# A change to a kernel

A Trainium2 kernel in raw Bass. Each change is traced through the code before it is run; then its result is given, and at the end why.

## The inputs

From the reference program:

~~~python
D_MODEL = 2048
BATCH = 1
SEQ = 1024
DEPTH = 1
DEC_BATCH = 1
DEC_SEQ = 64
PAST_LEN = 2048
CHUNK = 64
QBLK = 128
EPS = 1e-6
NEG = -1e30
H_A = 8
KV_A = 2
D_A = 128
G_A = H_A // KV_A
H_IDX = 16
D_IDX = 64
TOPK_MAX = 256
H_B = 16
KV_B = 2
D_B = 64
G_B = H_B // KV_B
WINDOW = 128
N_BUCKETS = 32
MAX_DIST = 128
W_A = H_A * D_A
W_B = H_B * D_B
SPLITS = (W_A, KV_A * D_A, KV_A * D_A, H_IDX * D_IDX, H_IDX, D_IDX, W_A,
          W_B, KV_B * D_B, KV_B * D_B, W_B, D_MODEL, D_MODEL)
P_TOTAL = sum(SPLITS)
_OFFS = tuple(sum(SPLITS[:i + 1]) for i in range(len(SPLITS) - 1))
kernel_name = "hybrid_dsa_swa_sink_stream_step"
_drawn_inputs = setup_inputs
def setup_inputs(seed: int = 0) -> dict:
    key = jax.random.key(seed)
    ks = jax.random.split(key, 16)
    f32 = jnp.float32
    def nrm(k, shape, scale):
        return jax.random.normal(k, shape, f32) * scale
    wbuf = min(WINDOW, PAST_LEN)
    return {
        "x_prompt": nrm(ks[0], (BATCH, SEQ, D_MODEL), 1.0),
        "x_sample": nrm(ks[1], (DEC_BATCH, DEC_SEQ, D_MODEL), 1.0),
        "cache_a_k": nrm(ks[2], (DEPTH, DEC_BATCH, PAST_LEN, KV_A, D_A), 1.0),
        "cache_a_v": nrm(ks[3], (DEPTH, DEC_BATCH, PAST_LEN, KV_A, D_A), 1.0),
        "cache_a_kidx": nrm(ks[4], (DEPTH, DEC_BATCH, PAST_LEN, D_IDX), 1.0),
        "cache_b_k": nrm(ks[5], (DEPTH, DEC_BATCH, wbuf, KV_B, D_B), 1.0),
        "cache_b_v": nrm(ks[6], (DEPTH, DEC_BATCH, wbuf, KV_B, D_B), 1.0),
        "rel_bias": nrm(ks[7], (N_BUCKETS, H_A + H_B), 0.5),
        "norm_g": 1.0 + nrm(ks[8], (DEPTH, D_MODEL), 0.02),
        "w_in": nrm(ks[9], (DEPTH, D_MODEL, P_TOTAL), D_MODEL ** -0.5),
        "sinks": nrm(ks[10], (DEPTH, H_B), 0.5),
        "w_br_a": nrm(ks[11], (DEPTH, W_A, D_MODEL), W_A ** -0.5),
        "w_br_b": nrm(ks[12], (DEPTH, W_B, D_MODEL), W_B ** -0.5),
        "w_out": nrm(ks[13], (DEPTH, D_MODEL, D_MODEL), D_MODEL ** -0.5),
        "final_g": 1.0 + nrm(ks[14], (D_MODEL,), 0.02),
    }
def setup_inputs(seed=0):
    import zlib
    import numpy as np
    out = dict(_drawn_inputs(seed))
    spreads = {}
    factors = {'norm_g': 2.853, 'sinks': 64.0, 'final_g': 7.739}
    for name, (base, spread) in spreads.items():
        noise = np.random.default_rng([zlib.crc32(name.encode()), seed]).standard_normal(out[name].shape)
        drawn = base * np.exp(spread * noise) if base else spread * noise
        out[name] = __import__('jax').numpy.asarray(drawn.astype(out[name].dtype))
    for name, factor in factors.items():
        out[name] = (out[name] * factor).astype(out[name].dtype)
    return out
~~~

## The kernel

This version passes the check below. Parts that the changes do not touch are left out, as marked.

~~~python
from contextlib import ExitStack
import numpy as np
import concourse.bass as bass
from concourse import mybir
F32 = mybir.dt.float32
F32R = mybir.dt.float32r
BF16 = mybir.dt.bfloat16
ALU = mybir.AluOpType
ACT = mybir.ActivationFunctionType
AX = mybir.AxisListType
P = 128
D = 2048
SEQ, DEC, PAST = 1024, 64, 2048
T = SEQ + DEC
KT = D // P
NB = SEQ // P
CHUNK, WINDOW = 64, 128
H_A, KV_A, D_A = 8, 2, 128
H_I, D_I = 16, 64
H_B, KV_B, D_B = 16, 2, 64
TOPK = 256
KEYS_S = PAST + DEC
# ... lines 23 to 27 left out
NEAR = 2 * P
# ... lines 29 to 78 left out
def normalise(nc, s, x_prompt, x_sample, norm_g, w_in):
    ps = s.ps
    RING = 3
    with Phase(nc) as ctx:
        def sb(name, shape, dt=F32):
            return ctx.enter_context(nc.sbuf_tensor(name, shape, dt))
        rows = sb("x_rows", [P, RING, D])
# ... lines 86 to 205 left out
def project(nc, s, w_in, cache_kidx, rel_bias, one_hot, cache_b_k, cache_b_v, outs):
    ps, pT = s.ps, s.pT
# ... lines 208 to 237 left out
    def score_steps(b):
        heads = H_I if b < NB else H_I // 2
        return [(h, c, w) for h in range(heads) for c, w in widths(b)]
    first_step, at = {}, 0
# ... lines 242 to 244 left out
    blocks = list(first_step)
    def steps_at(b, tile, tiles, k):
        steps, at, places = score_steps(b), tile * KT + k, tiles * KT
        return [(first_step[b] + j, *steps[j]) for j in range(len(steps) * at // places,
                                                              len(steps) * (at + 1) // places)]
    with Phase(nc) as ctx:
        def sb(name, shape, dt=F32):
            return ctx.enter_context(nc.sbuf_tensor(name, shape, dt))
# ... lines 253 to 263 left out
        kv = score[:, 0:6 * P].rearrange("p (k t) -> p k t", k=6)
# ... lines 265 to 370 left out
        def _(act):
# ... lines 372 to 402 left out
            def store_block(i, load_next=True):
# ... lines 404 to 407 left out
                rows = bass.ds(i * P, P)
                for dst, col, width in ((outs["p_a_k"][0, 0, rows], 0, 2 * P), (outs["p_a_v"][0, 0, rows], 2 * P, 2 * P)):
                    act.dma_start(dst.rearrange("p k d -> p (k d)"), kv_nat[:, col:col + width]).then_inc(kv_stored, 16)
                act.dma_start(s.v_b[rows, :], kv_nat[:, 5 * P:6 * P]).then_inc(kv_stored, 16)
            split_hi(1)
            evacuate(0, 0, "copy", lambda r: pT[WI:WI + M0, :], None, None, M0)
            for what, x in numbered():
# ... lines 415 to 440 left out
                elif what == "bias line":
                    act.wait_ge(mask_made, len(blocks))
                    load_kv(SEQ, DEC)
                elif what == "turn the sample":
# ... lines 445 to 447 left out
                    for dst, col, width in ((outs["s_a_k"][0, 0], 0, 2 * P), (outs["s_a_v"][0, 0], 2 * P, 2 * P),
                                            (outs["s_b_k"][0, 0, CHUNK:WINDOW], 4 * P, P),
                                            (outs["s_b_v"][0, 0, CHUNK:WINDOW], 5 * P, P)):
                        act.dma_start(dst.rearrange("p k d -> p (k d)"), kv_nat[0:DEC, col:col + width]).then_inc(
                            kv_stored, 16)
                    act.dma_start(s.v_b[SEQ:T, :], kv_nat[0:DEC, 5 * P:6 * P]).then_inc(kv_stored, 16)
                    act.wait_ge(line_out, 2)
                    for heads, src in ((slice(0, H_A), line_a), (slice(H_A, H_A + H_B), line[H_A:H_A + H_B, :])):
                        act.dma_start(s.lines[heads], src.unsqueeze(1).to_broadcast([src.shape[0], P, RELS])).then_inc(
# ... lines 457 to 460 left out
        def _(pe):
# ... lines 462 to 493 left out
            for what, x in numbered():
# ... lines 495 to 502 left out
                elif what == "bias line":
                    pe.wait_ge(consts_in, 32)
                    pe.matmul(ps[0:H_A + H_B, 7, 0:RELS], table, hot, start=True, stop=True).then_inc(line_done, 1)
# ... lines 506 to 515 left out
                elif what == "sample keys" and x < 2:
                    pe.wait_ge(scratch_in, 16 * (2 + 4 * len(blocks[:-1]) + 2 * (x + 1)))
# ... lines 518 to 525 left out
                elif what == "scores":
                    pe.wait_ge(kidx_ready, 4 if x == NB else 1)
                    pe.wait_ge(q_ready, blocks.index(x) + 1)
        @block.vector
        def _(dve):
# ... lines 531 to 537 left out
            def copy_block(m, rows):
                dve.wait_ge(kv_turned, m + 1)
                dve.tensor_copy(kv_nat[0:rows, 0:4 * P], ps[0:rows, 6, :])
                dve.tensor_copy(kv_nat[0:rows, 4 * P:6 * P], ps[0:rows, 7, 0:2 * P]).then_inc(kv_copied, 1)
            for what, x in numbered():
                if what == "natural":
# ... lines 544 to 548 left out
                    dve.tensor_copy(nat[0:DEC, NB, :], ps[0:DEC, 7, 3 * M0:4 * M0]).then_inc(nat_copied, 1)
                    dve.wait_ge(nat_copied, 3)
                    scale = H_I ** -0.5
# ... lines 552 to 554 left out
                    dve.tensor_scalar(wi_s[DEC:P, :], by_pair[:, 1, :], scale, None, ALU.mult).then_inc(nat_copied, 1)
# ... lines 556 to 562 left out
                elif what == "sample keys":
# ... lines 564 to 566 left out
                    if x < 2:
# ... lines 568 to 570 left out
                        split_keys(slice(x * SEQ, (x + 1) * SEQ), src, 2 + x).then_inc(kidx_ready, 1)
                    else:
                        dve.wait_ge(scratch_in, 16 * fills)
                        split_keys(slice(PAST, KEYS_S), scratch[:, 0:DEC], 4).then_inc(kidx_ready, 1)
                        dve.wait_ge(kidx_ready, 4)
                        dve.sem_inc(scratch_used, 1)
                elif what == "scores":
# ... lines 578 to 598 left out
                    for k, (h, c, w) in enumerate(score_steps(b)):
                        n = first_step[b] + k
                        dve.wait_ge(relu_done, n + 1)
                        if h == 0:
                            if k == 0 and b > blocks[0]:
                                dve.wait_ge(mask_made, blocks.index(b))
# ... lines 605 to 617 left out
                    else:
                        half = KEYS_S // 2
                        for g in range(2):
                            dve.tensor_copy(scratch[0:DEC, :], score[DEC:P, g * half:(g + 1) * half]).then_inc(
# ... lines 622 to 640 left out
                elif what == "bias line":
                    dve.wait_ge(line_done, 1)
                    dve.tensor_copy(line, ps[0:H_A + H_B, 7, 0:RELS]).then_inc(line_out, 1)
                    dve.wait_ge(line_out, 1)
                    dve.sem_inc(kv_copied, 1)
                    dve.tensor_scalar(line_a, line[0:H_A, :], line[0:H_A, 0:1], None, ALU.subtract).then_inc(line_out, 1)
                elif what == "turn the sample":
                    dve.wait_ge(mask_out, 16 * len(blocks))
# ... lines 649 to 664 left out
def shifted_lines(s, first, rows, head_step, heads, width):
    return bass.AP(s.lines.tensor, first * P * RELS + P - 1,
                   [[RELS - 1, rows], [head_step * P * RELS, heads], [1, width]])
def attend_a(nc, s, sample, values, cache_k=None, own_values=None, rel_bias=None):
    ps, pT = s.ps, s.pT
    W = KEYS_S if sample else SEQ
    KB_N = -(-W // P)
    PER = 2 if sample else 4
    R = DEC if sample else P
    NEAR_W = P + DEC if sample else NEAR
    SLOTS = 1 if sample else 2
    RING = 4
    AHEAD = RING - 1
# ... lines 678 to 692 left out
    with Phase(nc) as ctx:
        def sb(name, shape, dt=F32):
            return ctx.enter_context(nc.sbuf_tensor(f"{name}_{tag}", shape, dt))
        k_raw = sb("k_raw", [P, PAST // P, KV_A * D_A] if sample else [P, KV_A, SEQ])
# ... lines 697 to 699 left out
        v_raw = sb("v_raw", [P, KB_N, KV_A * D_A])
        v_hi = sb("v_hi", [P, KB_N, KV_A * D_A], F32R)
        v_lo = sb("v_lo", [P, KB_N, KV_A * D_A], F32R)
        near = sb("near", [P, 2 * PER, NEAR_W])
        near_hi = sb("near_hi", [P, 2 * PER, NEAR_W], F32R)
        near_lo = sb("near_lo", [P, 2 * PER, NEAR_W], F32R)
        far = sb("far", [P, 2 * PER])
        mask = sb("mask", [P, SLOTS, W], BF16)
        q_raw = sb("q_raw", [P, SLOTS, H_A * R])
        q_hi = sb("q_hi", [P, SLOTS, H_A * R], F32R)
        q_lo = sb("q_lo", [P, SLOTS, H_A * R], F32R)
        prob = sb("prob", [P, RING, W])
        chunk_max = sb("chunk_max", [P, RING, 8])
        neg_max, total, inverse = (sb(name, [P, RING]) for name in ("neg_max", "total", "inverse"))
        pt_hi = sb("pt_hi", [P, PT_SLOTS, KB_N, PER * P], F32R)
# ... lines 715 to 724 stand in the diff
        q_in, mask_in = (q_in0, q_in1), (mask_in0, mask_in1)
        k_in = semaphores(nc, ctx, *[f"k_in{k}_{tag}" for k in range(PAST // 512 if sample else 2)])
        table_in = semaphores(nc, ctx, f"table_in0_{tag}", f"table_in1_{tag}")
        block = ctx.block()
        def pool_scales(n):
            return n % 4 != 3
        def scale_probs(engine, n):
            probs = prob[:, n % RING, 0:width[units[n][0]]]
            engine.tensor_scalar(probs, probs, inverse[:, n % RING:n % RING + 1], None, ALU.mult).then_inc(
                scaled_pool if pool_scales(n) else scaled_dve, 1)
        def first_of(b):
# ... lines 736 to 741 stand in the diff
            def load_keys(part):
                sp.dma_start(k_raw[:, :, key_parts[part]], pT[KA:KA + KV_A * D_A, key_parts[part]].rearrange(
                    "(k p) t -> p k t", p=P)).then_inc(k_in[part], 16)
            def load_cached(c):
                sp.dma_start(k_raw[:, 4 * c:4 * c + 4, :], cache_k[0, 0, 512 * c:512 * (c + 1)].rearrange(
                    "(b p) k d -> p b (k d)", p=P)).then_inc(k_in[c], 16)
            def load_far(rows, src):
                sp.dma_start(far[rows, :], src, allow_slow_non_contiguous=True).then_inc(far_in, 16)
            def load_q(b):
                slot = b % SLOTS
                if b >= 2 and not sample:
                    sp.wait_ge(q_made, b - 1)
                    sp.wait_ge(logits_done, first_chunk[first_of(b - 1)])
                sp.dma_start(q_raw[:, slot, :].rearrange("p (h t) -> p h t", h=H_A),
                             pT[QA:QA + H_A * D_A, b * P:b * P + R].rearrange("(h p) t -> p h t", p=P)).then_inc(q_in[slot], 16)
                if sample:
                    for half in range(2):
                        sp.dma_start(mask[DEC * half:DEC * (half + 1), 0, :], s.masks[SEQ:T, :]).then_inc(mask_in[0], 16)
                elif b >= 2:
                    sp.dma_start(mask[:, slot, 0:width[b]], s.masks[b * P:(b + 1) * P, 0:width[b]]).then_inc(mask_in[slot], 16)
            if sample:
# ... lines 763 to 765 left out
                for half in range(2):
                    rows = slice(DEC * half, DEC * (half + 1))
                    sp.dma_start(near[rows, :, :], shifted_lines(s, half, DEC, 2, H_A // 2, NEAR_W)).then_inc(
# ... lines 769 to 771 left out
                sp.dma_start(k_own[:, :, :], pT[KA:KA + KV_A * D_A, SEQ:T].rearrange("(k p) t -> p k t", p=P)).then_inc(
# ... lines 773 to 776 left out
            else:
                load_keys(0)
                load_q(0)
                for part, heads in enumerate(table_parts):
                    sp.dma_start(near[:, heads, :], shifted_lines(s, heads.start, P, 1, PER, NEAR_W)).then_inc(
# ... lines 782 to 785 left out
            sp.dma_start(v_raw[:, 0:W // P, :], values.rearrange("(b p) k d -> p b (k d)", p=P)).then_inc(v_in, 16)
            if sample:
                sp.dma_start(v_raw[0:DEC, KB_N - 1, :], own_values.rearrange("p k d -> p (k d)")).then_inc(v_in, 16)
            def load_z(g):
                b, kv = qblocks[g // 2], g % 2
# ... lines 791 to 798 left out
            for g in range(groups):
                b, kv = qblocks[g // 2], g % 2
                if kv == 1 and b + 2 in qblocks:
                    load_q(b + 2)
                sp.wait_ge(u_made, g + 1)
                row = kv * (H_A // KV_A) * D_A
# ... lines 805 to 809 left out
                sp.wait_ge(u_stored[k], 16 * (groups // 2))
        @block.gpsimd
        def _(pool):
            if not sample:
                pool.memset(mask[:, 0:2, 0:NEAR], 0.0).then_inc(masks_set, 1)
# ... lines 815 to 834 stand in the diff
        @block.scalar
        def _(act):
            def q_hi_of(b):
                i = qblocks.index(b)
                act.wait_ge(q_in[b % SLOTS], 16 * (i // 2 + 1))
                if i >= 2:
# ... lines 841 to 852 stand in the diff
                act.activation(prob[:, n % RING, 0:w], prob[:, n % RING, 0:w], ACT.Exp, bias=neg_max[:, n % RING:n % RING + 1],
                               accum_out=total[:, n % RING:n % RING + 1]).then_inc(exp_done, 1)
            def turned_hi(n):
                g, col = n // PER, (n % PER) * P
                if g >= PT_SLOTS and n % PER == 0:
                    act.wait_ge(pv_done, g - PT_SLOTS + 1)
                for j, (k0, count) in enumerate(banks(n)):
                    t = first_bank[n] + j
                    r = P if (k0 + count) * P <= W else W % P
                    act.wait_ge(turned, t + 1)
                    act.copy(pt_hi[0:r, n // PER % PT_SLOTS, k0:k0 + count, col:col + P],
                             ps[0:r, 3 + t % 3, 0:count * P].rearrange("p (k c) -> p k c", c=P)).then_inc(pt_hi_made, 1)
            if sample:
                for i in range(n_kT):
                    kv, k0 = i % 2, 512 * (i // 2)
                    act.wait_ge(kT_done, i + 1)
                    act.copy(k_hi[:, kv, k0:k0 + 512], ps[:, i % 6, :]).then_inc(k_hi_made, 1)
                    if i == 1:
                        q_hi_of(NB)
                act.wait_ge(own_k_in, 16)
                act.copy(k_hi[:, :, PAST:W], k_own[:, :, :]).then_inc(k_hi_made, 1)
                for half in range(2):
                    act.wait_ge(table_in[half], 16)
                act.copy(near_hi[:, :, :], near[:, :, :]).then_inc(near_hi_made, 1)
            else:
                act.wait_ge(k_in[0], 16)
                act.copy(k_hi[:, :, key_parts[0]], k_raw[:, :, key_parts[0]]).then_inc(k_hi_made, 1)
                q_hi_of(0)
                for part, heads in enumerate(table_parts):
                    act.wait_ge(table_in[part], 16)
                    act.copy(near_hi[:, heads, :], near[:, heads, :]).then_inc(near_hi_made, 1)
# ... lines 884 to 894 stand in the diff
                    q_hi_of(b + 1)
# ... lines 896 to 901 stand in the diff
                i = qblocks.index(b)
                dve.wait_ge(q_hi_made, i + 1)
                dve.scalar_tensor_tensor(out=q_lo[:, b % SLOTS, :], in0=q_raw[:, b % SLOTS, :], scalar=D_A ** -0.5,
                                         in1=q_hi[:, b % SLOTS, :].bitcast(F32), op0=ALU.mult,
                                         op1=ALU.subtract).then_inc(q_made, 1)
            def k_lo_of(part):
                cols = key_parts[part]
                dve.wait_ge(k_hi_made, part + 1)
                dve.tensor_tensor(k_lo[:, :, cols], k_raw[:, :, cols], k_hi[:, :, cols].bitcast(F32),
                                  ALU.subtract).then_inc(k_made, 1)
            def near_lo_of(part, heads):
                dve.wait_ge(near_hi_made, part + 1)
                dve.tensor_tensor(near_lo[:, heads, :], near[:, heads, :], near_hi[:, heads, :].bitcast(F32),
                                  ALU.subtract).then_inc(table_made, 1)
# ... lines 916 to 933 left out
            def turned_lo(n):
                col = (n % PER) * P
                for j, (k0, count) in enumerate(banks(n)):
# ... lines 937 to 939 left out
                    dve.tensor_tensor(pt_lo[0:r, n // PER % PT_SLOTS, k0:k0 + count, col:col + P],
                                      ps[0:r, 3 + t % 3, 0:count * P].rearrange("p (k c) -> p k c", c=P),
                                      pt_hi[0:r, n // PER % PT_SLOTS, k0:k0 + count, col:col + P].bitcast(F32),
                                      ALU.subtract).then_inc(pt_made, 1)
# ... lines 944 to 950 left out
            if sample:
                for i in range(n_kT):
                    kv, k0 = i % 2, 512 * (i // 2)
                    dve.wait_ge(k_hi_made, i + 1)
                    dve.tensor_tensor(k_lo[:, kv, k0:k0 + 512], ps[:, i % 6, :],
                                      k_hi[:, kv, k0:k0 + 512].bitcast(F32), ALU.subtract).then_inc(k_made, 1)
                    if i == 1:
                        q_lo_of(NB)
                dve.wait_ge(k_hi_made, n_kT + 1)
                dve.tensor_tensor(k_lo[:, :, PAST:W], k_own[:, :, :], k_hi[:, :, PAST:W].bitcast(F32),
                                  ALU.subtract).then_inc(k_made, 1)
# ... lines 962 to 967 left out
            dve.wait_ge(far_in, 32 if sample else 16)
# ... lines 969 to 987 left out
        def _(pe):
            if sample:
                for i in range(n_kT):
                    if i % 2 == 0:
                        pe.wait_ge(k_in[i // 2], 16)
                    kv, k0 = i % 2, 4 * (i // 2)
                    if i >= 6:
                        pe.wait_ge(k_made, i - 5)
# ... lines 996 to 998 left out
                    last.then_inc(kT_done, 1)
                pe.wait_ge(k_made, n_kT + 1)
                pe.wait_ge(mask_in[0], 32)
                pe.wait_ge(table_made, 1)
            else:
                pe.wait_ge(masks_set, 2)
            def logits(n):
                b, u = units[n]
                kv, slot, w_all = u // PER, b % SLOTS, width[b]
                if not sample and n in (0, first_of(2)):
                    pe.wait_ge(k_made, 1 if n == 0 else 2)
                if not sample and n in (0, PER):
                    pe.wait_ge(table_made, n // PER + 1)
                if u == 0:
                    pe.wait_ge(q_made, qblocks.index(b) + 1)
# ... lines 1014 to 1031 left out
            def turn(n):
                pe.wait_ge(scaled_pool if pool_scales(n) else scaled_dve,
                           sum(pool_scales(m) == pool_scales(n) for m in range(n + 1)))
                for j, (k0, count) in enumerate(banks(n)):
# ... lines 1036 to 1038 left out
                    for k in range(count):
                        c0 = (k0 + k) * P
                        r = min(P, W - c0)
                        last = pe.transpose(ps[0:r, 3 + t % 3, k * P:(k + 1) * P], prob[:, n % RING, c0:c0 + r],
                                            s.ident[:, :])
                    last.then_inc(turned, 1)
            def meet_values(g):
# ... lines 1046 to 1053 stand in the diff
                for k in range(blocks_):
                    r = min(P, W - k * P)
                    for v_, p_ in ((v_hi, pt_hi), (v_hi, pt_lo), (v_lo, pt_hi)):
                        last = pe.matmul(ps[:, 6 + g % 2, 0:PER * P], v_[0:r, k, kv * D_A:(kv + 1) * D_A],
                                         p_[0:r, g % PT_SLOTS, k, :], start=k == 0 and v_ is v_hi and p_ is pt_hi,
                                         stop=k == blocks_ - 1 and v_ is v_lo)
                last.then_inc(pv_done, 1)
            for n in range(AHEAD):
                logits(n)
            for n in range(len(units)):
                if n + AHEAD < len(units):
                    logits(n + AHEAD)
                if n >= PER and n % PER == PT_SLOTS - 1:
# ... lines 1067 to 1069 left out
def attend_b(nc, s, sinks, cache_k, cache_v):
    ps, pT = s.ps, s.pT
    units = [(b, u) for b in range(NB) for u in range(4)] + [(NB, u) for u in range(2)]
    W_S = WINDOW + DEC
    RING = 3
    AHEAD = RING - 1
    table_heads = [slice(h, h + 4) for h in range(0, H_B, 4)]
# ... lines 1077 to 1079 left out
    with Phase(nc) as ctx:
        def sb(name, shape, dt=F32):
            return ctx.enter_context(nc.sbuf_tensor("b_" + name, shape, dt))
        k_raw = sb("k_raw", [P, KV_B, T])
        k_hi = sb("k_hi", [P, KV_B, T], F32R)
        k_lo = sb("k_lo", [P, KV_B, T], F32R)
        c_raw = sb("cache_raw", [P, KV_B, 2, D_B])
        ks_hi = sb("ks_hi", [P, KV_B, W_S], F32R)
        ks_lo = sb("ks_lo", [P, KV_B, W_S], F32R)
        v_raw = sb("v_raw", [P, NB + 2, P])
        v_hi = sb("v_hi", [P, NB + 2, P], F32R)
        v_lo = sb("v_lo", [P, NB + 2, P], F32R)
        tab = sb("tab", [P, H_B, NEAR])
# ... lines 1093 to 1114 left out
        table_in = semaphores(nc, ctx, *[f"b_table_in{k}" for k in range(len(table_heads))])
# ... lines 1116 to 1133 left out
        def _(sp):
            def load_q(b):
                r = block_rows(b)
                if b >= 2:
                    sp.wait_ge(q_made, Q_PARTS * (b - 1))
                src = pT[QB:QB + H_B * D_B, b * P:b * P + r].rearrange("(h d) t -> d h t", d=D_B)
                for half in range(2):
                    sp.dma_start(q_raw[D_B * half:D_B * (half + 1), b % 2, 0:H_B * r].rearrange("p (h t) -> p h t", h=H_B),
                                 src).then_inc(q_in[b % 2], 16)
            def load_keys(part):
                for half in range(2):
# ... lines 1145 to 1163 stand in the diff
            def rows_of(n):
                b, u = units[n]
                heads = 8 if b == NB else 4
                return slice(u * heads * D_B, (u + 1) * heads * D_B), slice(b * P, b * P + block_rows(b)), heads
            def load_z(n):
                if n >= 2:
                    sp.wait_ge(u_made, n - 1)
                rows, tok, heads = rows_of(n)
                kv = kv_of(n)
                part = z[D_B * kv:D_B * (kv + 1), n % 2, :].rearrange("p (h t) -> p h t", h=heads)
                sp.dma_start(part, pT[ZB:ZB + H_B * D_B, tok][rows, :].rearrange("(h d) t -> d h t", d=D_B)).then_inc(
# ... lines 1175 to 1180 stand in the diff
                    load_q(b + 2)
                if n == TABLE_AT - 4:
                    sp.wait_ge(table_made, len(table_heads))
                    for half in range(2):
                        sp.dma_start(tab_s[DEC * half:DEC * (half + 1), :, :],
                                     shifted_lines(s, H_A + half, DEC, 2, H_B // 2, W_S)).then_inc(sample_table_in, 16)
# ... lines 1187 to 1189 left out
        def _(pool):
            def q_lo_of(b, parts):
                w = H_B * block_rows(b) // Q_PARTS
                pool.wait_ge(q_hi_made, b + 1)
                for k in parts:
                    low = q_pair[D_B:P, b % 2, k * w:(k + 1) * w]
                    pool.tensor_tensor(low, q_raw[D_B:P, b % 2, k * w:(k + 1) * w], low.bitcast(F32),
                                       ALU.subtract).then_inc(q_made, 1)
                    pool.wait_ge(q_made, Q_PARTS * b + k + 1)
            def mask_corners(part):
                heads = table_heads[part]
                pool.wait_ge(table_in[part], 16)
                pool.memset(tab[0:CHUNK, heads, NEAR - CHUNK:NEAR], NEG_R)
                pool.memset(tab[CHUNK:P, heads, 0:CHUNK], NEG_R).then_inc(tab_ready, 1)
                pool.wait_ge(tab_ready, part + 1)
            mask_corners(0)
            q_lo_of(0, [0, 1])
# ... lines 1207 to 1218 stand in the diff
                pool.wait_ge(inv_made, n + 1)
# ... lines 1220 to 1225 stand in the diff
        @block.scalar
        def _(act):
            def q_hi_of(b):
                act.wait_ge(q_in[b % 2], 32 * (b // 2 + 1))
                if b >= 2:
                    act.wait_ge(logits_done, first_of(b - 1))
                w = H_B * block_rows(b)
                act.copy(q_pair[:, b % 2, 0:w], q_raw[:, b % 2, 0:w]).then_inc(q_hi_made, 1)
            def exps(n):
                w = shape(n)[0]
                act.wait_ge(max_made, n + 1)
                if n >= RING:
                    act.wait_ge(turned, first_turn[n - RING + 1])
                for k in range(4):
                    act.activation(prob[:, n % RING, k, 0:w], ps[:, 2 * (n % 2) + k // 2, (k % 2) * w:(k % 2 + 1) * w],
                                   ACT.Exp, bias=small[:, n % RING, 2, k:k + 1], accum_out=small[:, n % RING, 5, k:k + 1])
                act.activation(small[:, n % RING, 4, :], small[:, n % RING, 3, :], ACT.Exp).then_inc(exp_done, 1)
            def turned_hi(n):
                if n >= 2:
                    act.wait_ge(pv_done, n - 1)
                for j, (_, r, _) in enumerate(shape(n)[1]):
                    t = first_turn[n] + j
                    act.wait_ge(turned, t + 1)
                    act.copy(pt_hi[0:r, n % 2, j, :], ps[0:r, 4 + t % 2, :]).then_inc(pt_hi_made, 1)
            def k_hi_of(part):
                act.wait_ge(k_in[part], 32)
                act.activation(k_hi[:, :, key_parts[part]], k_raw[:, :, key_parts[part]], ACT.Copy,
                               scale=D_B ** -0.5).then_inc(k_hi_made, 1)
            k_hi_of(0)
            q_hi_of(0)
            for part, heads in enumerate(table_heads):
# ... lines 1257 to 1276 stand in the diff
                turned_hi(n)
                if n + AHEAD < len(units):
                    exps(n + AHEAD)
                if u == 2 and b + 2 <= NB:
                    q_hi_of(b + 2)
        @block.vector
        def _(dve):
# ... lines 1284 to 1311 left out
            def turned_lo(n):
                for j, (_, r, _) in enumerate(shape(n)[1]):
                    t = first_turn[n] + j
                    dve.wait_ge(pt_hi_made, t + 1)
                    dve.tensor_tensor(pt_lo[0:r, n % 2, j, :], ps[0:r, 4 + t % 2, :],
                                      pt_hi[0:r, n % 2, j, :].bitcast(F32), ALU.subtract).then_inc(pt_made, 1)
            def gate(n):
                b, u = units[n]
                rows = slice(D_B * kv_of(n), D_B * (kv_of(n) + 1))
                h0, heads = (0, 8) if b == NB else (4 * (u % 2), 4)
                dve.wait_ge(pv_done, n + 1)
                dve.wait_ge(z_in[n % 2], 16 * (n // 2 + 1))
                dve.tensor_tensor(s.u_b[rows, h0:h0 + heads, b * P:b * P + block_rows(b)],
                                  ps[rows, 6 + n % 2, :].rearrange("p (h t) -> p h t", h=heads),
                                  z[rows, n % 2, :].rearrange("p (h t) -> p h t", h=heads), ALU.mult).then_inc(u_made, 1)
            def key_lo(lo, keys, hi):
                return dve.scalar_tensor_tensor(out=lo, in0=keys, scalar=D_B ** -0.5, in1=hi.bitcast(F32),
                                                op0=ALU.mult, op1=ALU.subtract)
            def k_lo_of(part):
                cols = key_parts[part]
                dve.wait_ge(k_hi_made, part + 1)
                key_lo(k_lo[:, :, cols], k_raw[:, :, cols], k_hi[:, :, cols]).then_inc(k_made, 1)
            k_lo_of(0)
            for part, heads in enumerate(table_heads):
                dve.wait_ge(table_hi, part + 1)
                dve.tensor_tensor(tab_lo[:, heads, :], tab[:, heads, :], tab_hi[:, heads, :].bitcast(F32),
                                  ALU.subtract).then_inc(table_made, 1)
# ... lines 1339 to 1351 stand in the diff
                                      ALU.subtract).then_inc(table_made, 1)
                if n + 1 < len(units):
                    invert_sums(n + 1)
                if n + AHEAD < len(units):
                    maxima(n + AHEAD)
                turned_lo(n)
# ... lines 1358 to 1361 left out
        def _(pe):
            def logits(n):
                b, u = units[n]
                w, kblocks, t0 = shape(n)
                kv = kv_of(n)
                pe.wait_ge(q_made, Q_PARTS * b + (2 * u + 2 if b == NB else u + 1))
                if n in (0, 8):
                    pe.wait_ge(k_made, 1 if n == 0 else 2)
                if n < len(table_heads):
# ... lines 1371 to 1377 stand in the diff
                    bank = ps[:, 2 * (n % 2) + half, :]
                    h = 4 * u + 2 * half
                    for part in ((tab_s_hi, tab_s_lo) if b == NB else (tab_hi, tab_lo)):
                        pe.matmul(bank[:, 0:2 * w], s.ident_r[:, :], part[:, h:h + 2, t0:t0 + w],
                                  start=part in (tab_hi, tab_s_hi), stop=False)
                    for k in range(2):
                        for k_, ks_ in ((k_hi, ks_hi), (k_lo, ks_lo)):
                            keys = ks_[:, kv, :] if b == NB else k_[:, kv, (b + 1) * P - w:(b + 1) * P]
# ... lines 1386 to 1388 left out
            def turn(n):
                pe.wait_ge(p_made, n + 1)
                for j, (_, r, c0) in enumerate(shape(n)[1]):
# ... lines 1392 to 1394 left out
                    for k in range(4):
                        last = pe.transpose(ps[0:r, 4 + t % 2, k * P:(k + 1) * P], prob[:, n % RING, k, c0:c0 + r],
                                            s.ident[:, :])
                    last.then_inc(turned, 1)
            def meet_values(n):
# ... lines 1400 to 1405 stand in the diff
                kblocks = shape(n)[1]
                for j, (row, r, _) in enumerate(kblocks):
                    for v_, p_ in ((v_hi, pt_hi), (v_hi, pt_lo), (v_lo, pt_hi)):
                        last = pe.matmul(ps[:, 6 + n % 2, :], v_[0:r, row, :], p_[0:r, n % 2, j, :],
                                         start=j == 0 and v_ is v_hi and p_ is pt_hi,
                                         stop=j == len(kblocks) - 1 and v_ is v_lo)
                last.then_inc(pv_done, 1)
            for n in range(AHEAD):
# ... lines 1414 to 1420 stand in the diff
                if n + AHEAD < len(units):
                    logits(n + AHEAD)
                turn(n)
                if n:
                    meet_values(n - 1)
            meet_values(len(units) - 1)
def merge(nc, s, w_br_a, w_br_b):
    ps = s.ps
    TILES = D // P
    with Phase(nc) as ctx:
        def sb(name, shape, dt=F32):
            return ctx.enter_context(nc.sbuf_tensor(name, shape, dt))
# ... lines 1433 to 1446 left out
        def _(sp):
            def load_w(n, q, first=False):
# ... lines 1449 to 1451 left out
                if q < 2:
                    for kv in range(KV_B):
                        row = (kv * (H_B // KV_B) + first_k) * D_B
                        sp.dma_start(s.w_raw[D_B * kv:D_B * (kv + 1), q, :, :], w_br_b[
                            0, row:row + KQ * D_B, cols].rearrange("(k d) c -> d k c", d=D_B)).then_inc(w_in_q[q], 16)
# ... lines 1457 to 1482 left out
        def _(pool):
            def split_lo(n):
                for q in range(QUARTERS):
                    pool.wait_ge(hi_made, n * 4 + (q + 1))
                    pool.tensor_tensor(s.w_lo[:, q, :, :], s.w_raw[:, q, :, :], s.w_hi[:, q, :, :].bitcast(F32),
                                       ALU.subtract).then_inc(lo_made, 1)
# ... lines 1489 to 1492 left out
        def _(act):
            def split_hi(n, first=False):
                for q in range(QUARTERS):
# ... lines 1496 to 1499 left out
                    act.copy(s.w_hi[:, q, :, :], s.w_raw[:, q, :, :]).then_inc(hi_made, 1)
# ... lines 1501 to 1503 left out
            for k in range(KB_T):
                act.copy(u_hi[:, k, :], s.u_b[:, k, :]).then_inc(u_hi_made, 1)
                if k == 0:
                    split_hi(0, first=True)
            for i in range(PAIRS):
                act.wait_ge(g_in[i % 2], 16 * (i // 2 + 1))
                act.copy(u_hi[:, KB_T + 2 * i:KB_T + 2 * i + 2, :], gates[:, i % 2, :, :]).then_inc(u_hi_made, 1)
# ... lines 1511 to 1520 left out
        def _(dve):
            for k in range(KB_T):
                dve.wait_ge(u_hi_made, k + 1)
                dve.tensor_tensor(u_lo[:, k, :], s.u_b[:, k, :], u_hi[:, k, :].bitcast(F32), ALU.subtract).then_inc(
                    u_made, 1)
            for i in range(PAIRS):
                tiles = slice(KB_T + 2 * i, KB_T + 2 * i + 2)
                dve.wait_ge(u_hi_made, KB_T + i + 1)
                dve.tensor_tensor(u_lo[:, tiles, :], gates[:, i % 2, :, :], u_hi[:, tiles, :].bitcast(F32),
                                  ALU.subtract).then_inc(u_made, 1)
# ... lines 1531 to 1577 left out
def output(nc, s, w_out, x_prompt, x_sample, final_g, y_prompt, y_sample):
    ps = s.ps
# ... lines 1580 to 1591 left out
    with Phase(nc) as ctx:
        def sb(name, shape, dt=F32):
            return ctx.enter_context(nc.sbuf_tensor(name, shape, dt))
# ... lines 1595 to 1654 left out
        def _(pool):
            pool.memset(ssq[:, :, :], 1.0).then_inc(ssq_clear, 1)
            with pool.Fori(0, 2 * STEPS // KT) as e:
                for k in range(KT):
                    pool.wait_ge(hi_made, e * KT + (k + 1))
                    pool.tensor_tensor(s.w_lo[:, k % 4, :, :], s.w_raw[:, k % 4, :, :],
                                       s.w_hi[:, k % 4, :, :].bitcast(F32), ALU.subtract).then_inc(lo_made, 1)
        @block.scalar
        def _(act):
            def split_hi(k, visit, used=None):
# ... lines 1665 to 1667 left out
                act.copy(s.w_hi[:, k % 4, :, :], s.w_raw[:, k % 4, :, :]).then_inc(hi_made, 1)
            def split_m(half, k):
# ... lines 1670 to 1673 left out
                act.copy(m_hi[:, k, 0:w], m_raw[:, k % 2, 0:w]).then_inc(m_hi_made, 1)
# ... lines 1675 to 1805 left out
        s.ps = ctx.enter_context(nc.psum_tensor("banks", [P, 8, 512], F32))
# ... lines 1807 to 1852 left out
~~~

## The check

Each version is built for the chip and then run in the instruction-level simulator with its race detector on. The run must end, and the outputs must be finite and agree with the reference within bounds. A version can fail by a data race, a semaphore race, a deadlock, NaN or inf, wrong values, a read of memory that it has not written, or a refusal by the build. The simulator fills memory that was never written with NaN and refuses most reads of bytes that still belong to an earlier tile.

## Change 1, to the kernel above

~~~diff
--- before.py
+++ after.py
@@ -715,10 +715,10 @@
         pt_lo = sb("pt_lo", [P, PT_SLOTS, KB_N, PER * P], F32R)
         z = sb("z", [P, 2, PER * P])
         u_out = sb("u_out", [P, 2, PER * P])
-        (own_k_in, v_in, far_in, kT_done, k_hi_made, k_made, v_made, near_hi_made, table_made, q_in0, q_in1, q_hi_made, q_made, mask_in0, mask_in1,
+        (own_k_in, v_in, far_in, kT_done, k_hi_made, k_made, v_hi_made, v_made, near_hi_made, table_made, q_in0, q_in1, q_hi_made, q_made, mask_in0, mask_in1,
          logits_done, chunk_out, max_made, exp_done, inv_made, scaled_pool, scaled_dve, turned, pt_hi_made, pt_made, pv_done, z_in0,
          z_in1, u_made, u_stored0, u_stored1, masks_set) = semaphores(nc, ctx, *[f"{x}_{tag}" for x in (
-             "own_k_in", "v_in", "far_in", "kT_done", "k_hi_made", "k_made", "v_made", "near_hi_made", "table_made", "q_in0", "q_in1", "q_hi_made",
+             "own_k_in", "v_in", "far_in", "kT_done", "k_hi_made", "k_made", "v_hi_made", "v_made", "near_hi_made", "table_made", "q_in0", "q_in1", "q_hi_made",
              "q_made", "mask_in0", "mask_in1", "logits_done", "chunk_out", "max_made", "exp_done", "inv_made", "scaled_pool", "scaled_dve", "turned",
              "pt_hi_made", "pt_made", "pv_done", "z_in0", "z_in1", "u_made", "u_stored0", "u_stored1", "masks_set")])
         z_in, u_stored = (z_in0, z_in1), (u_stored0, u_stored1)
@@ -736,6 +736,9 @@
             return qblocks.index(b) * 2 * PER
         n_kT = 2 * (PAST // 512)
         key_parts = (slice(0, NEAR), slice(NEAR, SEQ))
+        value_parts = (slice(0, W // P),) if sample else [slice(k, k + 2) for k in range(0, NB, 2)]
+        values_at = [0, 7, 19, 35]
+        units_of_part = [2 * PER * k for k in range(0, NB, 2)]
         table_parts = (slice(0, PER), slice(PER, 2 * PER))
         @block.sync
         def _(sp):
@@ -815,20 +818,19 @@
                 pool.wait_ge(masks_set, 1)
                 pool.memset(mask[0:CHUNK, 0, P - CHUNK:P], NEG)
                 pool.memset(mask[0:CHUNK, 1, NEAR - CHUNK:NEAR], NEG).then_inc(masks_set, 1)
-            def values_lo():
-                pool.wait_ge(v_in, 32 if sample else 16)
-                pool.wait_ge(v_made, 1)
-                full = W // P
+            def values_lo(part):
+                pool.wait_ge(v_hi_made, part + 1)
                 if sample:
-                    pool.tensor_tensor(v_lo[0:DEC, full, :], v_raw[0:DEC, full, :], v_hi[0:DEC, full, :].bitcast(F32),
-                                       ALU.subtract)
-                pool.tensor_tensor(v_lo[:, 0:full, :], v_raw[:, 0:full, :], v_hi[:, 0:full, :].bitcast(F32),
+                    pool.tensor_tensor(v_lo[0:DEC, KB_N - 1, :], v_raw[0:DEC, KB_N - 1, :],
+                                       v_hi[0:DEC, KB_N - 1, :].bitcast(F32), ALU.subtract)
+                rows = value_parts[part]
+                pool.tensor_tensor(v_lo[:, rows, :], v_raw[:, rows, :], v_hi[:, rows, :].bitcast(F32),
                                    ALU.subtract).then_inc(v_made, 1)
             if sample:
-                values_lo()
+                values_lo(0)
             for n in range(len(units)):
-                if n == AHEAD and not sample:
-                    values_lo()
+                if not sample and n - 1 in values_at:
+                    values_lo(values_at.index(n - 1))
                 if pool_scales(n):
                     pool.wait_ge(inv_made, n + 1)
                     scale_probs(pool, n)
@@ -841,12 +843,11 @@
                     act.wait_ge(logits_done, first_chunk[first_of(b - 1)])
                 act.activation(q_hi[:, b % SLOTS, :], q_raw[:, b % SLOTS, :], ACT.Copy, scale=D_A ** -0.5).then_inc(
                     q_hi_made, 1)
-            def values_hi():
+            def values_hi(part):
                 act.wait_ge(v_in, 32 if sample else 16)
-                full = W // P
                 if sample:
-                    act.copy(v_hi[0:DEC, full, :], v_raw[0:DEC, full, :])
-                act.copy(v_hi[:, 0:full, :], v_raw[:, 0:full, :]).then_inc(v_made, 1)
+                    act.copy(v_hi[0:DEC, KB_N - 1, :], v_raw[0:DEC, KB_N - 1, :])
+                act.copy(v_hi[:, value_parts[part], :], v_raw[:, value_parts[part], :]).then_inc(v_hi_made, 1)
             def exps(n):
                 act.wait_ge(max_made, n + 1)
                 w = width[units[n][0]]
@@ -884,11 +885,9 @@
                 act.wait_ge(k_in[1], 16)
                 act.copy(k_hi[:, :, key_parts[1]], k_raw[:, :, key_parts[1]]).then_inc(k_hi_made, 1)
             if sample:
-                values_hi()
+                values_hi(0)
             for n in range(AHEAD):
                 exps(n)
-            if not sample:
-                values_hi()
             for n in range(len(units)):
                 b, u = units[n]
                 if u == 2 and b + 1 in qblocks:
@@ -896,6 +895,8 @@
                 turned_hi(n)
                 if n + AHEAD < len(units):
                     exps(n + AHEAD)
+                if not sample and n in values_at:
+                    values_hi(values_at.index(n))
         @block.vector
         def _(dve):
             def q_lo_of(b):
@@ -1046,8 +1047,8 @@
                 n = g * PER
                 kv = g % 2
                 pe.wait_ge(pt_made, first_bank[n + PER])
-                if g == 0:
-                    pe.wait_ge(v_made, 2)
+                if n in (units_of_part if not sample else (0,)):
+                    pe.wait_ge(v_made, 1 if sample else units_of_part.index(n) + 1)
                 if g >= 2:
                     pe.wait_ge(u_made, g - 1)
                 blocks_ = key_blocks(n)
@@ -1145,19 +1146,22 @@
                     sp.dma_start(k_raw[D_B * half:D_B * (half + 1), :, key_parts[part]],
                                  pT[KB:KB + KV_B * D_B, key_parts[part]].rearrange("(k d) t -> d k t", d=D_B)).then_inc(
                         k_in[part], 16)
+            def load_table(part):
+                heads = table_heads[part]
+                sp.dma_start(tab[:, heads, :], shifted_lines(s, H_A + heads.start, P, 1, heads.stop - heads.start,
+                                                             NEAR)).then_inc(table_in[part], 16)
             load_keys(0)
             load_q(0)
-            for part, heads in enumerate(table_heads):
-                sp.dma_start(tab[:, heads, :], shifted_lines(s, H_A + heads.start, P, 1, heads.stop - heads.start,
-                                                             NEAR)).then_inc(table_in[part], 16)
+            load_table(0)
             sp.dma_start(sink[:, :], sinks[0, :].partition_broadcast(P)).then_inc(sinks_in, 16)
             for half in range(2):
                 sp.dma_start(sink_s[DEC * half:DEC * (half + 1), :], sinks[0, half:H_B:2].partition_broadcast(DEC),
                              allow_slow_non_contiguous=True).then_inc(sinks_in, 16)
-            load_q(1)
-            load_keys(1)
+            load_table(1)
             for half in range(2):
                 sp.dma_start(c_raw[:, :, half, :], cache_k[0, 0]).then_inc(cache_in, 16)
+            load_table(2)
+            load_table(3)
             sp.dma_start(v_raw[:, 0:NB, :], s.v_b[0:SEQ, :].rearrange("(b p) c -> p b c", p=P)).then_inc(v_in, 16)
             sp.dma_start(v_raw[0:DEC, NB, :], s.v_b[SEQ:T, :]).then_inc(v_in, 16)
             sp.dma_start(v_raw[:, NB + 1, :], cache_v[0, 0].rearrange("p k d -> p (k d)")).then_inc(v_in, 16)
@@ -1175,6 +1179,8 @@
                     z_in[n % 2], 16)
             load_z(0)
             load_z(1)
+            load_q(1)
+            load_keys(1)
             for n in range(len(units)):
                 b, u = units[n]
                 if u == 0 and b + 2 <= NB:
@@ -1207,12 +1213,13 @@
             for part in range(1, len(table_heads)):
                 mask_corners(part)
             q_lo_of(0, [2, 3])
-            pool.wait_ge(v_in, 48)
-            pool.wait_ge(v_made, 1)
-            pool.tensor_tensor(v_lo[0:DEC, NB, :], v_raw[0:DEC, NB, :], v_hi[0:DEC, NB, :].bitcast(F32), ALU.subtract)
-            pool.tensor_tensor(v_lo[:, NB + 1, :], v_raw[:, NB + 1, :], v_hi[:, NB + 1, :].bitcast(F32), ALU.subtract)
-            pool.tensor_tensor(v_lo[:, 0:NB, :], v_raw[:, 0:NB, :], v_hi[:, 0:NB, :].bitcast(F32),
-                               ALU.subtract).then_inc(v_made, 1)
+            def values_lo():
+                pool.wait_ge(v_made, 1)
+                pool.tensor_tensor(v_lo[0:DEC, NB, :], v_raw[0:DEC, NB, :], v_hi[0:DEC, NB, :].bitcast(F32), ALU.subtract)
+                for blocks in (slice(NB + 1, NB + 2), slice(0, NB)):
+                    last = pool.tensor_tensor(v_lo[:, blocks, :], v_raw[:, blocks, :], v_hi[:, blocks, :].bitcast(F32),
+                                              ALU.subtract)
+                last.then_inc(v_made, 1)
             for n in range(len(units)):
                 w = shape(n)[0]
                 probs = prob[:, n % RING, :, 0:w]
@@ -1220,6 +1227,9 @@
                 pool.tensor_tensor(probs, probs, small[:, n % RING, 6, :].unsqueeze(2).to_broadcast([P, 4, w]),
                                    ALU.mult).then_inc(p_made, 1)
                 b, u = units[n]
+                if n == 0:
+                    values_lo()
+                    pool.wait_ge(v_made, 2)
                 if n < Q_PARTS * NB:
                     pool.wait_ge(p_made, n + 1)
                     q_lo_of(n // Q_PARTS + 1, [n % Q_PARTS])
@@ -1257,20 +1267,21 @@
                 act.wait_ge(tab_ready, part + 1)
                 act.copy(tab_hi[:, heads, :], tab[:, heads, :]).then_inc(table_hi, 1)
             exps(0)
-            q_hi_of(1)
-            k_hi_of(1)
+            exps(1)
+            act.wait_ge(cache_turned, 1)
+            act.activation(ks_hi[:, :, 0:WINDOW], ps[:, 7, 0:2 * P].rearrange("p (k t) -> p k t", k=KV_B), ACT.Copy,
+                           scale=D_B ** -0.5).then_inc(keys_s_hi, 1)
             act.wait_ge(v_in, 48)
             act.copy(v_hi[0:DEC, NB, :], v_raw[0:DEC, NB, :])
             act.copy(v_hi[:, NB + 1, :], v_raw[:, NB + 1, :])
             act.copy(v_hi[:, 0:NB, :], v_raw[:, 0:NB, :]).then_inc(v_made, 1)
-            exps(1)
-            act.wait_ge(cache_turned, 1)
-            act.activation(ks_hi[:, :, 0:WINDOW], ps[:, 6, 0:2 * P].rearrange("p (k t) -> p k t", k=KV_B), ACT.Copy,
-                           scale=D_B ** -0.5)
-            act.activation(ks_hi[:, :, WINDOW:W_S], k_raw[:, :, SEQ:T], ACT.Copy, scale=D_B ** -0.5).then_inc(
-                keys_s_hi, 1)
+            q_hi_of(1)
             for n in range(len(units)):
                 b, u = units[n]
+                if n == 2:
+                    k_hi_of(1)
+                    act.activation(ks_hi[:, :, WINDOW:W_S], k_raw[:, :, SEQ:T], ACT.Copy, scale=D_B ** -0.5).then_inc(
+                        keys_s_hi, 1)
                 if n == TABLE_AT:
                     act.wait_ge(sample_table_in, 32)
                     act.copy(tab_s_hi[:, :, :], tab_s).then_inc(table_hi, 1)
@@ -1339,13 +1350,15 @@
             for n in range(AHEAD):
                 maxima(n)
             invert_sums(0)
-            k_lo_of(1)
             dve.wait_ge(keys_s_hi, 1)
-            key_lo(ks_lo[:, :, 0:WINDOW], ps[:, 6, 0:2 * P].rearrange("p (k t) -> p k t", k=KV_B),
-                   ks_hi[:, :, 0:WINDOW])
-            key_lo(ks_lo[:, :, WINDOW:W_S], k_raw[:, :, SEQ:T], ks_hi[:, :, WINDOW:W_S]).then_inc(keys_s_made, 1)
+            key_lo(ks_lo[:, :, 0:WINDOW], ps[:, 7, 0:2 * P].rearrange("p (k t) -> p k t", k=KV_B),
+                   ks_hi[:, :, 0:WINDOW]).then_inc(keys_s_made, 1)
             for n in range(len(units)):
                 b, u = units[n]
+                if n == 3:
+                    k_lo_of(1)
+                    dve.wait_ge(keys_s_hi, 2)
+                    key_lo(ks_lo[:, :, WINDOW:W_S], k_raw[:, :, SEQ:T], ks_hi[:, :, WINDOW:W_S]).then_inc(keys_s_made, 1)
                 if n == TABLE_AT + 1:
                     dve.wait_ge(table_hi, len(table_heads) + 1)
                     dve.tensor_tensor(tab_s_lo[:, :, :], tab_s, tab_s_hi[:, :, :].bitcast(F32),
@@ -1371,7 +1384,7 @@
                     pe.wait_ge(table_made, n + 1)
                 if b == NB and u == 0:
                     pe.wait_ge(table_made, len(table_heads) + 1)
-                    pe.wait_ge(keys_s_made, 1)
+                    pe.wait_ge(keys_s_made, 2)
                 if n >= 2:
                     pe.wait_ge(exp_done, n - 1)
                 for half in range(2):
@@ -1400,6 +1413,7 @@
                 pe.wait_ge(pt_made, first_turn[n + 1])
                 if n == 0:
                     pe.wait_ge(v_made, 2)
+                if n == 1:
                     pe.wait_ge(keys_s_made, 1)
                 if n >= 2:
                     pe.wait_ge(u_made, n - 1)
@@ -1414,7 +1428,7 @@
                 logits(n)
             pe.wait_ge(cache_in, 32)
             for kv in range(KV_B):
-                last = pe.transpose(ps[:, 6, kv * P:(kv + 1) * P], c_raw[:, kv, :, :].rearrange("p e d -> p (e d)"),
+                last = pe.transpose(ps[:, 7, kv * P:(kv + 1) * P], c_raw[:, kv, :, :].rearrange("p e d -> p (e d)"),
                                     s.ident[:, :])
             last.then_inc(cache_turned, 1)
             for n in range(len(units)):
~~~

### Trace

1. The hunks, in diff order.
 - `attend_a`: new semaphore `v_hi_made`.
 - `value_parts`, `values_at = [0, 7, 19, 35]` and `units_of_part` are added.
 - Pool's `values_lo` goes by part and waits on `v_hi_made`; its `v_in` wait is gone.
 - ACT's `values_hi` goes by part and is issued at the end of loop trips. PE waits for a part's `v_made`.
 - `attend_b`, SP: tables, `load_q(1)` and `load_keys(1)` are reordered.
 - `attend_b`, Pool: `values_lo` moves into trip 0, after the scaling, with a `v_made` 2 wait.
 - `attend_b`, ACT: `exps(1)` is earlier, the cached-key turn is read from bank 7, and `k_hi_of(1)` with the own-key tail moves to trip 2.
 - `attend_b`, DVE: the cached part goes first, the tail at trip 3. PE waits: `keys_s_made` 2 in sample logits, 1 in `meet_values(1)`; the transposes go to bank 7.

2. Names and lists of `attend_a`. The variable tuple and the string list both gain `v_hi_made` between `k_made` and `v_made`, so unpacking stays aligned. For the prompt NB = 8 gives slices 0:2, 2:4, 4:6, 6:8 and PER = 4 gives `units_of_part` = 0, 16, 32, 48. For the sample KB_N = ceil(2112/128) = 17, so `KB_N - 1` = 16 equals the old `full`, and slice 0:16 is the old range. Every written row has the same coverage as before.

3. Does Pool read `v_raw` unordered now that its `v_in` wait is gone? ACT's `values_hi` waits `v_in` 16 (32 for the sample), then copies and increments `v_hi_made`; Pool waits `part + 1`. The DMA is ordered before ACT, and ACT before Pool. The sample's first ACT copy has no increment of its own, but the later copy on the same engine has it, and the Trainium skill calls ScalarE's queue strict FIFO. This closes on the `v_hi_made` wait.

4. Do PE's waits cover the rows it reads? `meet_values(g)` has n = 4g. First trip: n = 0, block 0, waits `v_made` 1 (rows 0:2). n = 8 is block 1, still rows 0:2, and needs no new wait. n = 16 is block 2 and waits 2; n = 32 waits 3; n = 48 waits 4, covering rows up to 8. `key_blocks` is left out, but `k_made` 1 suffices for keys until `first_of(2)`, and those keys are only 0:NEAR, two blocks; the causal mask load width `0:width[b]` fits the same growth. The sample waits 1 at n = 0, which Pool's only increment meets. `v_made` is now incremented by Pool alone, so its values are unambiguous.

5. Can Pool's new blocking waits close a cycle? At Pool trip 1, `values_lo(0)` needs ACT to finish trip 0: `turned_hi(0)` and `exps(3)`. `turned_hi(0)` needs `turn(0)`, hence Pool's scaling of 0, already issued. `exps(3)` needs the maxima of unit 3, whose logits PE issues ahead of `turn(0)`. None of these needs Pool's unit 1. At Pool trip 8, ACT trip 7 is needed: unit 7 is scaled by DVE since 7 % 4 == 3, and `exps(10)` reuses slot 2, free after `turn(6)`, which Pool scaled at trip 6. PE's `logits(10)` precedes `turn(7)`. Trips 20 and 36 repeat this, as 19 % 4 and 35 % 4 are 3. PE's `meet_values(0)` comes after trip 4 begins and needs only part 0. Part 1 is made at Pool trip 8 and needed for g = 4, not before PE trip 20; part 2 at 20, needed after 36; part 3 at 36, needed after 52. No cycle shows in the printed lines.

6. The `attend_b` SP order. Table loads keep one semaphore each, so order does not alter their counts. `load_q(1)` and `load_keys(1)` now follow `load_z(1)`; neither `load_z(0)` nor `load_z(1)` waits, since the `u_made` wait is for n >= 2. The loop's `load_q(2)` waits `q_made` 4, produced by Pool before its loop from block 0. No load is held behind a consumer that needs it.

7. Bank 7 in `attend_b`. PE writes 256 columns of bank 7 after `logits(1)`, and increments `cache_turned`. ACT waits that, reads bank 7, and increments `keys_s_hi` to 1. DVE waits 1, reads bank 7, and increments `keys_s_made` to 1. Who touches bank 7 next? `meet_values(n)` writes bank 6 + n % 2, so n = 0 writes bank 6, untouched by the transposes, and n = 1 writes bank 7 after `pe.wait_ge(keys_s_made, 1)`. Logits use banks 0 to 3 and turns 4 and 5. The Trainium skill makes two engines on one bank and quadrant at once an error, reads included; here ACT's read and DVE's read are separated by `keys_s_hi`, and PE's write by `keys_s_made`. Ordered throughout.

8. The split keys. At ACT trip 2, `k_hi_of(1)` waits `k_in[1]` 32, then the tail reads `k_raw[:, :, SEQ:T]`, in the same order relative to that wait as earlier; `keys_s_hi` becomes 2. DVE trip 3: `k_lo_of(1)` waits `k_hi_made` 2, then `keys_s_hi` 2, then the tail makes `keys_s_made` 2. PE's sample logits wait 2, so both column ranges of `ks_hi` and `ks_lo` are written. Prompt unit 8 (block 2) waits `k_made` 2, issued at PE trip 6; DVE reaches trip 3 from unit-3 work that needs only logits up to 5. ACT reaches trip 2 after `turned_hi(1)` and `exps(3)`, with `maxima(3)` issued in DVE trip 1. No cycle.

9. Startup of `attend_b`. ACT: `exps(0)`, `exps(1)`, turn read, values, `q_hi_of(1)`. `exps(1)` needs `maxima(1)`, which DVE does before its `keys_s_hi` wait. `cache_turned` needs only `logits(1)` and `cache_in`. Pool trip 0 needs `inv_made` 1 after `exps(0)`, then `v_made` 1 from ACT, whose `v_in` 48 needs three unblocked DMAs. Then Pool makes `v_made` 2 and goes to `q_lo_of(1, [0])`, needing `q_hi_made` 2 from ACT before its loop. PE trip 2's `logits(4)` needs `q_made` 5, made there. PE trips 0 and 1 need `q_made` 3 and 4, made before Pool's loop. `meet_values(0)` waits `v_made` 2, free of PE's later work.

10. Pool's values in `attend_b`. Removing `v_in` 48 is covered by ACT's `v_in` wait before the `v_made` increment. The last of three subtractions carries the increment; each Q7 core works on its own 16 partitions and completion needs all eight, so the earlier two are finished. Every operand is SBUF, legal for Pool.

11. Weighing. The riskiest new access is `meet_values(1)` writing bank 7 after the cached-key reads, closed by `pe.wait_ge(keys_s_made, 1)` under `if n == 1`. Next is the partial `v_lo`, closed by the per-part `v_made` waits. The left-out helpers `key_blocks` and `maxima` leave a small residue. The forecast is that the run ends with correct outputs.

Verdict before the run: it passes the check (chance of passing: 88 in 100).

### Result

The version passed the check.

## Why change 1 passed

A near version failed with a data race:

~~~text
RaceCondition: Serialization hazard (Pool instruction with Q7 core 4 reading SBUF partitions 64-79 then Pool instruction with Q7 core 0 reading SBUF partitions 64-79): the earlier instruction is Pool instruction #398 and engine Pool is only synchronized with Pool instructions through #395 when the current instruction issues; two Q7 cores both reading, or both writing, the same 16 SBUF partitions at the same time can corrupt data and hang the Pool engine (seen on trn2 hardware). Make the Pool engine wait for the earlier instruction's completion before it issues the current one.
Earlier instruction:
[cut]
~~~

From that version to this one:

~~~diff
--- before.py
+++ after.py
@@ -1230,4 +1230,5 @@
                 if n == 0:
                     values_lo()
+                    pool.wait_ge(v_made, 2)
                 if n < Q_PARTS * NB:
                     pool.wait_ge(p_made, n + 1)
~~~

The riskiest place is Pool's trip 0 in `attend_b`. The three `v_lo` subtractions start at partition 0, and the last two span all 128 partitions. Next comes `q_lo_of(1, [0])`, whose operands are `[D_B:P, ...]` and so start at partition 64.

The deciding rule comes from the message: two Q7 cores reading, or both writing, the same 16 partitions at once can corrupt data and hang the Pool engine. Cores are counted from the operand's start, so partitions 64-79 belong to core 4 in the subtractions and to core 0 in the query subtraction. The Trainium skill's GPSIMD page adds that consecutive Pool instructions are no barrier between cores.

The wait `pool.wait_ge(p_made, n + 1)` covers only the scaling, issued before `values_lo()`. The added `pool.wait_ge(v_made, 2)` waits for the last subtraction. Without it the near version failed: core 4, then core 0, on partitions 64-79, with Pool synchronized only through #395. Likely #395 is the scaling and #398 the last subtraction; the later instruction is likely the query subtraction.

Before the change the subtractions preceded the unit-0 scaling, so `p_made` 1 covered them too. Bank 7 is ordered by `keys_s_hi` and `keys_s_made`. Behaviour on a chip: not run.

The trace in hindsight. The forecast was right, but no step reached the riskiest place. Step 9 passes from "Pool makes `v_made` 2" to `q_lo_of` and looks only for blocking. Step 10 checks the three subtractions among themselves, all starting at partition 0, and not the next Pool instruction, which starts at 64.

Step 8 is loose in "needs only logits up to 5": the last maxima in DVE's trip 2 are `maxima(4)`, so the start of trip 3 needs logits only up to 4; its conclusion is not affected. Step 11 is false in "The riskiest new access is `meet_values(1)`": the near version shows it is the Pool pair.

Steps 4 and 5 rest on left-out lines, `key_blocks` and the place of the `meet_values` calls. The pass settles those doubts for the simulator.

To carry over. When Pool work moves between a Pool instruction and the wait on its semaphore, compare the start partitions of the moved operands with those of the next Pool instruction.
